# A change to a kernel

A Trainium2 kernel in raw Bass. Each change is traced through the code before it is run; then its result is given, and at the end why.

## The inputs

From the reference program:

~~~python
D_MODEL = 1024
BATCH = 1
SEQ = 256
DEPTH = 2
HEAD_DIM = 64
N_HEADS_DIFF = 4
N_HEADS_DIL = 6
N_HEADS_MOBA = 6
N_HEADS_MIX = N_HEADS_DIFF + N_HEADS_DIL + N_HEADS_MOBA
MIX_WIDTH = N_HEADS_MIX * HEAD_DIM
DIFF_HALF = HEAD_DIM // 2
ROPE_THETA = 500000.0
ROPE_FRACTION = 4
DILATED_PAIRS = ((128, 1), (512, 4), (2048, 16))
MOBA_BLOCK = 256
MOBA_TOPK = 3
MOBA_Q_CHUNK = 64
Q_BLOCK = 128
MEM_LEN = 256
N_HEADS_MEM = 4
MEM_WIDTH = N_HEADS_MEM * HEAD_DIM
D_FF = -(-(8 * D_MODEL) // (3 * 256)) * 256
EPS = 1e-6
kernel_name = "hymba_style_diff_dilated_moba_hybrid"
_drawn_inputs = setup_inputs
def setup_inputs(seed: int = 0) -> dict:
    key = jax.random.key(seed)
    ks = iter(jax.random.split(key, 40))
    def nrm(shape, scale):
        return jax.random.normal(next(ks), shape, dtype=jnp.float32) * scale
    def gain(shape):
        return 1.0 + nrm(shape, 0.02)
    L = DEPTH
    return {
        "x": nrm((BATCH, SEQ, D_MODEL), 1.0),
        "mem": nrm((BATCH, MEM_LEN, D_MODEL), 1.0),
        "positions": jnp.broadcast_to(jnp.arange(SEQ, dtype=jnp.int32)[None, :], (BATCH, SEQ)),
        "norm_mix": gain((L, D_MODEL)),
        "w_in": nrm((L, D_MODEL, 3 * MIX_WIDTH), D_MODEL ** -0.5),
        "qn_diff": gain((L, DIFF_HALF)),
        "kn_diff": gain((L, DIFF_HALF)),
        "lambda_q1": nrm((L, DIFF_HALF), 0.1),
        "lambda_k1": nrm((L, DIFF_HALF), 0.1),
        "lambda_q2": nrm((L, DIFF_HALF), 0.1),
        "lambda_k2": nrm((L, DIFF_HALF), 0.1),
        "subln_diff": gain((L, HEAD_DIM)),
        "qn_dil": gain((L, HEAD_DIM)),
        "kn_dil": gain((L, HEAD_DIM)),
        "qn_moba": gain((L, HEAD_DIM)),
        "kn_moba": gain((L, HEAD_DIM)),
        "w_out": nrm((L, MIX_WIDTH, D_MODEL), MIX_WIDTH ** -0.5),
        "norm_cross": gain((L, D_MODEL)),
        "norm_mem": gain((L, D_MODEL)),
        "w_mq": nrm((L, D_MODEL, MEM_WIDTH), D_MODEL ** -0.5),
        "w_mkv": nrm((L, D_MODEL, 2 * MEM_WIDTH), D_MODEL ** -0.5),
        "qn_mem": gain((L, HEAD_DIM)),
        "kn_mem": gain((L, HEAD_DIM)),
        "w_mo": nrm((L, MEM_WIDTH, D_MODEL), MEM_WIDTH ** -0.5),
        "norm_ffn": gain((L, D_MODEL)),
        "w_gate_up": nrm((L, D_MODEL, 2 * D_FF), D_MODEL ** -0.5),
        "w_down": nrm((L, D_FF, D_MODEL), D_FF ** -0.5),
    }
def setup_inputs(seed=0):
    import zlib
    import numpy as np
    out = dict(_drawn_inputs(seed))
    spreads = {}
    factors = {'norm_mix': 2.747,
     'qn_diff': 6.413,
     'kn_diff': 6.077,
     'lambda_q1': 8.0,
     'subln_diff': 4.376,
     'qn_dil': 8.0,
     'kn_dil': 8.0,
     'qn_moba': 8.0,
     'kn_moba': 8.0,
     'norm_cross': 8.0,
     'norm_mem': 8.0,
     'qn_mem': 8.0,
     'kn_mem': 8.0,
     'norm_ffn': 2.97}
    for name, (base, spread) in spreads.items():
        noise = np.random.default_rng([zlib.crc32(name.encode()), seed]).standard_normal(out[name].shape)
        drawn = base * np.exp(spread * noise) if base else spread * noise
        out[name] = __import__('jax').numpy.asarray(drawn.astype(out[name].dtype))
    for name, factor in factors.items():
        out[name] = (out[name] * factor).astype(out[name].dtype)
    return out
~~~

## The kernel

This version passes the check below. Parts that the changes do not touch are left out, as marked.

~~~python
import math
from contextlib import ExitStack
import numpy as np
import concourse.bass as bass
from concourse import mybir
P = 128
F32 = mybir.dt.float32
F32R = mybir.dt.float32r
I32 = mybir.dt.int32
ALU = mybir.AluOpType
ACT = mybir.ActivationFunctionType
AX_X = mybir.AxisListType.X
D = 1024
SEQ = 256
DEPTH = 2
# ... lines 16 to 20 left out
FF = 2816
EPS = 1e-6
THETA = 500000.0
T = SEQ // P
# ... lines 25 to 27 left out
FCH = FF // P
PAIRS = FCH // 2
RING = 3
U_QKV, U_MKV, U_OUT, U_MQ, U_MO, U_FFN = 0, 12, 14, 18, 20, 21
COLUMNS = (2, 0, 3, 1, 4, 5)
UNITS = U_FFN + 3 * PAIRS
FILLS = UNITS // RING
assert UNITS % RING == 0 and U_FFN % RING == 0
X_MIX, X_CROSS, X_FFN = range(3)
# ... lines 37 to 44 left out
ROT = (((2 * DIFF, 32, 4, 0, 0), (4, 64, 8, 4 * HD, 8)),
# ... lines 46 to 49 left out
        self.sem, self.per_layer = sem, per_layer
    def at(self, layer, k):
        return layer * self.per_layer + k
def trunk(nc, x, mem, positions, w, gains, consts, out):
    with ExitStack() as ctx:
        def sb(name, shape, dt=F32):
            return ctx.enter_context(nc.sbuf_tensor(name, shape, dt))
        def signal(name, per_layer=1):
            return Signal(ctx.enter_context(nc.semaphore(name)), per_layer)
        raw = [sb(f"raw{s}", [P, 2048]) for s in range(RING)]
        whi = [sb(f"whi{s}", [P, 2048], F32R) for s in range(RING)]
        wlo = [sb(f"wlo{s}", [P, 2048], F32R) for s in range(RING)]
        xs = sb("xs", [P, T, D])
        mem_sb = sb("mem_sb", [P, T, D])
        both = sb("both", [P, 2, KC, SEQ], F32R)
# ... lines 65 to 82 left out
        ahi = [sb(f"ahi{b}", [P, SEQ], F32R) for b in range(2)]
        alo = [sb(f"alo{b}", [P, SEQ], F32R) for b in range(2)]
# ... lines 85 to 87 left out
        small_gu = [qkv[:, 0, 1536 + 512 * b:2048 + 512 * b].rearrange("p (j n) -> p j n", j=2) for b in range(2)]
        gu = [qkv[:, 1, 512 + 512 * b:1024 + 512 * b].rearrange("p (j n) -> p j n", j=2) for b in range(2)]
# ... lines 90 to 123 left out
        rs = sb("rs", [P, 2, T])
# ... lines 125 to 136 left out
        ps = ctx.enter_context(nc.psum_tensor("ps", [P, 8, 512], F32))
# ... lines 138 to 161 left out
        s_out = signal("stored")
# ... lines 163 to 166 left out
        hi_done = [signal(f"hi_done{s}", FILLS) for s in range(RING)]
        lo_done = [signal(f"lo_done{s}", FILLS) for s in range(RING)]
        used = [signal(f"used{s}", FILLS) for s in range(RING)]
        summed = signal("summed", len(SUMS))
        x_new = signal("x_new", 3 * T * 2)
# ... lines 172 to 206 left out
        kmT_ps, kmT_out = signal("kmT_ps", 1), signal("kmT_out", 1)
        qmT_ps, qmT_out = signal("qmT_ps", T), signal("qmT_out", T)
        m_scores, m_max, m_probs = (signal(n, 4) for n in ("m_scores", "m_max", "m_probs"))
        m_pT_act, m_pT_dve = signal("m_pT_act", 1), signal("m_pT_dve", 3)
# ... lines 211 to 218 stand in the diff
        act_hi = signal("act_hi", FCH)
        act_lo = signal("act_lo", FCH)
        down_even = signal("down_even", PAIRS)
        root_in = signal("root_in")
# ... lines 223 to 227 left out
        def rotary(part, rot, scratch):
# ... lines 229 to 235 left out
            lo, hi = slice(0, half), slice(half, 2 * half)
            return v, cos, sin, m, lo, hi
        def heads_of_half(part, half):
            return qkv[:, :, part * D + 512 * half:part * D + 512 * half + 512]
        def dmas_before_ffn(s, upto=U_FFN):
            return sum(1 for u in range(upto) if u % RING == s)
        per_layer_dmas = [dmas_before_ffn(s) + PAIRS * (2 if s < 2 else 1) for s in range(RING)]
        def raw_level(layer, u, pair=0):
            s = u % RING
            if u < U_FFN:
# ... lines 246 to 249 left out
        def fill(u, pair=0):
            return u // RING + pair
        def used_before(layer, u, pair=0):
            return used[u % RING].at(layer, fill(u, pair))
        def used_after(layer, u, pair=0):
            return used[u % RING].at(layer, fill(u, pair) + 1)
        def row_gains(layer, u):
            if not U_MKV <= u < U_OUT:
                return [(slice(0, 2048 if u // 2 != U_MQ // 2 else 4 * MEM_W), None)]
            return [(slice(512 * k, 512 * k + 512), g_rows[:, layer, G_MEM, 4 * (u - U_MKV) + k:4 * (u - U_MKV) + k + 1])
# ... lines 260 to 270 left out
        def gu_banks(b, j):
            return ps[:, 2 * b:2 * b + 2, 256 * j:256 * j + 256]
        block = ctx.enter_context(nc.Block())
        @block.sync
        def _(sp):
            x_in = x.rearrange("b (t p) d -> p (b t) d", p=P)
            sp.dma_start(ident, consts["ident"]).then_inc(s_ident.sem, 16)
            sp.dma_start(xs[:, 0, :], x_in[:, 0, :]).then_inc(s_x[0].sem, 16)
            def load(layer, u, src, pair=0):
                s = u % RING
                if layer or u >= RING:
                    sp.wait_ge(hi_done[s].sem, hi_done[s].at(layer, fill(u, pair)))
                    sp.wait_ge(lo_done[s].sem, lo_done[s].at(layer, fill(u, pair)))
                for dst, part in src:
                    sp.dma_start(dst, part).then_inc(raw_in[s].sem, 16)
            def view(u, k):
                return raw[u % RING][:].rearrange("p (k n) -> p k n", k=k)
            for layer in range(DEPTH):
# ... lines 289 to 295 left out
                for i, c in enumerate(COLUMNS):
                    for h in range(2):
                        u = U_QKV + 2 * i + h
                        if layer == u == 0:
                            for k in range(4):
                                sp.dma_start(view(0, 4)[:, k, :], w_in[:, k, 512 * c:512 * c + 512]).then_inc(s_first[k].sem, 16)
                            sp.dma_start(xs[:, 1, :], x_in[:, 1, :]).then_inc(s_x[1].sem, 16)
                            continue
# ... lines 304 to 310 left out
                for h in range(2):
                    u = U_MQ + h
                    load(layer, u, [(raw[u % RING][:, 0:1024].rearrange("p (k n) -> p k n", k=4),
                                     w_mq[:, 4 * h:4 * h + 4, :])])
                load(layer, U_MO, [(view(U_MO, 2), w_mo)])
                with sp.Fori(0, PAIRS) as i:
                    for b in range(2):
                        u = U_FFN + b
                        dst = raw[u % RING][:].rearrange("p (k j n) -> p k j n", k=KC, j=2)
                        load(layer, u, [(dst[:, :, j, :], w_gu[:, :, j, bass.ds(i * 256 + b * 128, 128)])
                                        for j in range(2)], i)
                    u = U_FFN + 2
                    load(layer, u, [(view(u, 2), w_down[:, bass.ds(i * 2, 2), :])], i)
            out_rows = out.rearrange("b (t p) d -> p (b t) d", p=P)
            for t in range(T):
                for c in range(2):
                    cols = slice(512 * c, 512 * c + 512)
                    sp.wait_ge(x_new.sem, x_new.at(DEPTH - 1, 8 + 2 * t + c + 1))
                    sp.dma_start(out_rows[:, t, cols], xs[:, t, cols]).then_inc(s_out.sem, 16)
            sp.wait_ge(s_out.sem, 16 * 2 * T)
        @block.gpsimd
        def _(pool):
            mem_rows = mem.rearrange("b (t p) d -> p (b t) d", p=P)
            with nc.allow_non_contiguous_dma(reason="256 positions"):
                pool.dma_start(pos_i[:], positions.rearrange("b (t p) -> p (b t)", p=P)).then_inc(s_pos.sem, 16)
            pool.dma_start(g_rot[:].rearrange("p l e n -> p (l e n)"),
                           gains["rot"].to_broadcast((P, DEPTH * 2 * NROT))).then_inc(s_rot.sem, 16)
            pool.dma_start(g_col[:].rearrange("p l e n -> p (l e n)"), consts["g_col"]).then_inc(s_rot.sem, 16)
# ... lines 339 to 343 left out
            def angles():
# ... lines 345 to 352 left out
                for i, quarter in ((0, 0.25), (1, 0.0)):
                    ins = pool.tensor_scalar(turns[:, i], ang[:, i], 1.0 / (2.0 * math.pi), quarter, ALU.mult, ALU.add)
                link(ins)
                link(pool.tensor_scalar(turns, turns, magic, None, ALU.add))
                link(pool.tensor_scalar(turns, turns, -magic, None, ALU.add))
                flat = ang.rearrange("p i t f -> p (i t f)")
                for n, part in enumerate(TWO_PI):
# ... lines 360 to 362 left out
                for n in range(len(TWO_PI)):
                    link(pool.tensor_tensor(flat, flat, two_pi[n], ALU.add))
                link(pool.tensor_scalar(ang[:, 0], ang[:, 0], math.pi / 2, None, ALU.add))
                pool.tensor_scalar(ang, ang, 3.1415925, -3.1415925, ALU.min, ALU.max).then_inc(s_cs.sem, 1)
            angles()
            def split_lo(layer, u, n=2048):
                s = u % RING
                pool.wait_ge(hi_done[s].sem, hi_done[s].at(layer, fill(u) + 1))
                pool.tensor_tensor(wlo[s][:, 0:n], raw[s][:, 0:n], whi[s][:, 0:n].bitcast(F32), ALU.subtract)\
                    .then_inc(lo_done[s].sem, 1)
# ... lines 373 to 384 left out
            for layer in range(DEPTH):
# ... lines 386 to 398 left out
                def rope_q(half):
                    for n in range(2):
# ... lines 401 to 405 left out
                        v, cos, sin, m, lo, hi = rotary(0, ROT[half][kind], rope)
# ... lines 407 to 433 left out
                if layer + 1 < DEPTH:
                    pool.wait_ge(x_new.sem, x_new.at(layer, 8 + 1))
                    split_lo(layer + 1, 1)
        @block.scalar
        def _(act):
            act.dma_start(g_rows[:].rearrange("p l g k -> p (l g k)"), consts["g_rows"]).then_inc(s_rows.sem, 16)
            act.dma_start(freqs[:], consts["freqs"]).then_inc(s_freq.sem, 16)
            def split_hi(layer, u, pair=0):
                s = u % RING
                if layer == 0 and u == 0:
                    for k in (2, 3):
                        cols = slice(512 * k, 512 * k + 512)
                        act.wait_ge(s_first[k].sem, 16)
                        ins = act.activation(whi[s][:, cols], raw[s][:, cols], ACT.Copy)
                        ins.then_inc((first_hi if k < 3 else hi_done[s]).sem, 1)
                    return
                act.wait_ge(raw_in[s].sem, raw_level(layer, u, pair))
                if layer or u >= RING:
                    act.wait_ge(used[s].sem, used_before(layer, u, pair))
                if layer == 0 and u == 1:
                    for k in range(4):
                        cols = slice(512 * k, 512 * k + 512)
                        ins = act.activation(whi[s][:, cols], raw[s][:, cols], ACT.Copy)
                        ins.then_inc((second_hi if k < 3 else hi_done[s]).sem, 1)
# ... lines 458 to 463 left out
                ins.then_inc(hi_done[s].sem, 1)
            def x_hi(layer, b, q):
# ... lines 466 to 468 left out
                for k in range(4):
                    c, tok, gain = chunk_of_x(layer, b, q, k)
                    ins = act.activation(thi[:, c, tok], ps[:, X_BANKS[b][q], k * P:(k + 1) * P], ACT.Copy, scale=gain)
                ins.then_inc(t_hi.sem, 1)
            def mem_hi(q):
                act.wait_ge(m_ps.sem, q + 1)
                act.activation(quarter(mhi, q), bank_as_chunks(MEM_BANKS[q]), ACT.Copy).then_inc(m_hi.sem, 1)
            def squares_of_x(layer, n, t):
                if layer == 0 and n == 0:
                    act.wait_ge(s_x[t].sem, 16)
                else:
                    act.wait_ge(x_new.sem, x_level(layer, n, 2 * t + 1))
# ... lines 481 to 484 left out
            for layer in range(DEPTH):
# ... lines 486 to 492 left out
                if layer == 0:
                    act.dma_start(table[:], consts["table"]).then_inc(s_table.sem, 16)
                    act.dma_start(small[:].rearrange("p l n -> p (l n)"),
                                  gains["small"].to_broadcast((P, DEPTH * N_SMALL))).then_inc(s_small.sem, 16)
# ... lines 497 to 500 left out
                def chunk_out(i, t):
                    if t == 0:
                        act.wait_ge(tile_done.sem, tile_done.at(layer, i + 1))
                    else:
                        act.wait_ge(used[(2 * i + 1) % RING].sem, used_after(layer, 2 * i + 1))
# ... lines 506 to 508 left out
                    act.activation(qkv[:, t, 512 * c:512 * c + 512], ps[:, proj_bank(i, t), :], ACT.Copy,
                                   scale=rs[:, 0, t:t + 1]).then_inc(proj_out.sem, 1)
# ... lines 511 to 537 left out
                def probT_out(m):
# ... lines 539 to 541 left out
                    act.activation(probT[m % 3], ps[:, 2, 0:384], ACT.Copy).then_inc(pT_out.sem, 1)
# ... lines 543 to 548 left out
                def heads_hi(e):
# ... lines 550 to 553 left out
                    act.activation(hhi[:, H_CHUNKS[e]:H_CHUNKS[e] + 2, :].rearrange("p k n -> p (k n)"), ps[:, H_BANKS[e], :],
                                   ACT.Copy).then_inc(h_hi.sem, 1)
                def mkv_tile(t):
                    if t == 0:
                        act.wait_ge(tile_done.sem, tile_done.at(layer, NCHUNK + 1))
                    else:
                        act.wait_ge(used[(U_MKV + 1) % RING].sem, used_after(layer, U_MKV + 1))
# ... lines 561 to 620 left out
                def query_out(t):
                    if t == 0:
                        act.wait_ge(mq_sum.sem, mq_sum.at(layer, 1))
                    else:
                        act.wait_ge(used[(U_MQ + 1) % RING].sem, used_after(layer, U_MQ + 1))
                    act.activation(qm[:, t, :], ps[:, QM_BANKS[t], 0:MEM_W], ACT.Copy).then_inc(mq_out.sem, 1)
                def queryT_out(t):
                    act.wait_ge(qmT_ps.sem, qmT_ps.at(layer, t + 1))
                    act.activation(qmT[:, :, t * P:(t + 1) * P], ps[:, MEM_T_BANKS[t], 0:SEQ].rearrange("p (j n) -> p j n", j=2),
                                   ACT.Copy).then_inc(qmT_out.sem, 1)
# ... lines 631 to 647 left out
                act.activation(m_probT[0], ps[:, M_PT_BANKS[0], :], ACT.Copy).then_inc(m_pT_act.sem, 1)
# ... lines 649 to 652 left out
                def heads_of_memory_hi(t):
                    act.wait_ge(omT_ps.sem, omT_ps.at(layer, t + 1))
                    act.activation(thi[:, 4:6, t * P:(t + 1) * P],
                                   ps[:, MEM_T_BANKS[t], SEQ:2 * SEQ].rearrange("p (j n) -> p j n", j=2), ACT.Copy)\
                        .then_inc(om_hi.sem, 1)
                heads_of_memory_hi(0)
                split_hi(layer, U_FFN)
                split_hi(layer, U_FFN + 1)
# ... lines 661 to 665 left out
                split_hi(layer, U_FFN + 2)
                def small_step(pair, b):
                    act.wait_ge(used[(U_FFN + b) % RING].sem, used_after(layer, U_FFN + b, pair))
                    if not_first(pair):
                        act.wait_ge(gu_done.sem, gu_done.at(layer, pair * 2 + b - 1))
                    act.activation(small_gu[b], gu_banks(b, 1), ACT.Copy).then_inc(small_out.sem, 1)
# ... lines 672 to 676 left out
                small_step(0, 0)
                silu_step(0, 0)
                split_hi(layer, U_FFN, 1)
                small_step(0, 1)
                silu_step(0, 1)
                split_hi(layer, U_FFN + 1, 1)
                with act.Fori(1, PAIRS - 1) as i:
                    small_step(i, 0)
                    silu_step(i, 0)
                    split_hi(layer, U_FFN + 2, i)
                    split_hi(layer, U_FFN, i + 1)
                    small_step(i, 1)
                    silu_step(i, 1)
                    split_hi(layer, U_FFN + 1, i + 1)
                small_step(PAIRS - 1, 0)
                silu_step(PAIRS - 1, 0)
# ... lines 693 to 700 stand in the diff
        def _(dve):
            links = [0]
            def link(ins):
                links[0] += 1
                ins.then_inc(dve_chain.sem, 1)
                dve.wait_ge(dve_chain.sem, links[0])
            def split_lo(layer, u, pair=0):
                s = u % RING
                dve.wait_ge(hi_done[s].sem, hi_done[s].at(layer, fill(u, pair) + 1))
                for cols, gain in row_gains(layer, u):
                    hi = whi[s][:, cols].bitcast(F32)
                    if gain is None:
                        ins = dve.tensor_tensor(wlo[s][:, cols], raw[s][:, cols], hi, ALU.subtract)
                    else:
                        ins = dve.scalar_tensor_tensor(wlo[s][:, cols], raw[s][:, cols], gain, hi, ALU.mult, ALU.subtract)
                ins.then_inc(lo_done[s].sem, 1)
            def rsqrt(n):
                v, h, y, t = (a[:, 0:n] for a in (nv, nh, ny, nt))
                dve.tensor_scalar(h, v, -0.5, None, ALU.mult)
                link(dve.tensor_scalar(y.bitcast(I32), v.bitcast(I32), -0.5, 1597463007.0, ALU.mult, ALU.add))
                for _ in range(3):
                    link(dve.tensor_tensor(t, y, h, ALU.mult))
                    link(dve.tensor_tensor(t, t, y, ALU.mult))
                    link(dve.scalar_tensor_tensor(y, t, 1.5, y, ALU.add, ALU.mult))
            def minus_rsqrt(n, out):
                v, h, y, t = (a[:, 0:n] for a in (nv, nh, ny, nt))
                dve.tensor_scalar(h, v, 0.5, None, ALU.mult)
                link(dve.tensor_scalar(y.bitcast(I32), v.bitcast(I32), -0.5, 1597463007.0, ALU.mult, ALU.add))
                for step in range(3):
                    link(dve.tensor_tensor(t, y, h, ALU.mult))
                    link(dve.tensor_tensor(t, t, y, ALU.mult))
                    if step < 2:
                        link(dve.scalar_tensor_tensor(y, t, -1.5, y, ALU.add, ALU.mult))
                    else:
                        link(dve.scalar_tensor_tensor(out, t.rearrange("p (t g) -> p t g", t=T), -1.5,
                                                      y.rearrange("p (t g) -> p t g", t=T), ALU.add, ALU.mult))
            def mean_eps(dst, sums, width):
                link(dve.tensor_scalar(dst, sums, 1.0 / width, EPS, ALU.mult, ALU.add))
# ... lines 739 to 747 left out
            def take_roots_of_x(layer, n):
                take_root()
                dve.tensor_copy(rs[:, n, :], ny[:, 0:T]).then_inc(rs_ready.sem, 1)
            def x_lo(layer, b, q):
                dve.wait_ge(t_hi.sem, t_hi.at(layer, 4 * b + place_of_x(b, q) + 1))
                for k in range(4):
                    c, tok, gain = chunk_of_x(layer, b, q, k)
                    ins = dve.scalar_tensor_tensor(tlo[:, c, tok], ps[:, X_BANKS[b][q], k * P:(k + 1) * P], gain,
                                                   thi[:, c, tok].bitcast(F32), ALU.mult, ALU.subtract)
                ins.then_inc(t_lo.sem, 1)
            def mem_lo_part(q):
                dve.wait_ge(m_hi.sem, q + 1)
                dve.tensor_tensor(quarter(mlo, q), bank_as_chunks(MEM_BANKS[q]), quarter(mhi, q).bitcast(F32),
                                  ALU.subtract).then_inc(m_lo.sem, 1)
# ... lines 762 to 765 left out
            def add_to_x(layer, stage, t, bank, scale=None, columns=(0, 1)):
                for c in columns:
                    if (stage, t, c) in SUMS:
                        dve.wait_ge(summed.sem, summed.at(layer, SUMS.index((stage, t, c)) + 1))
                    else:
                        unit = ((U_OUT + 2 + c,), (U_MO,), (U_FFN + 2, PAIRS - 1))[stage]
                        dve.wait_ge(used[unit[0] % RING].sem, used_after(layer, *unit))
                    cols = slice(512 * c, 512 * c + 512)
                    if scale is None:
                        ins = dve.tensor_tensor(xs[:, t, cols], ps[:, bank(t, c), :], xs[:, t, cols], ALU.add)
                    else:
                        ins = dve.scalar_tensor_tensor(xs[:, t, cols], ps[:, bank(t, c), :], scale[:, t:t + 1],
                                                       xs[:, t, cols], ALU.mult, ALU.add)
                    ins.then_inc(x_new.sem, 1)
# ... lines 780 to 799 left out
            for layer in range(DEPTH):
                if layer == 0:
                    for k in range(2):
                        cols = slice(512 * k, 512 * k + 512)
                        dve.wait_ge(s_first[k].sem, 16)
                        dve.tensor_copy(whi[0][:, cols], raw[0][:, cols]).then_inc(first_hi_dve.sem, 1)
                    x_lo(layer, X_MIX, 0)
                    for k in range(4):
                        cols = slice(512 * k, 512 * k + 512)
# ... lines 809 to 812 left out
                        else:
                            dve.wait_ge(hi_done[0].sem, 1)
                        ins = dve.tensor_tensor(wlo[0][:, cols], raw[0][:, cols], whi[0][:, cols].bitcast(F32), ALU.subtract)
                    ins.then_inc(lo_done[0].sem, 1)
# ... lines 817 to 824 left out
                def reduce_squares(e):
# ... lines 826 to 828 left out
                    dve.tensor_reduce(g32[:, part, :, 0:512 // w], sqc[:].rearrange("p t (g w) -> p t g w", w=w), AX_X,
                                      ALU.add).then_inc(reduced.sem, 1)
# ... lines 831 to 876 left out
                def rope_k(half):
                    dve.wait_ge(s_tab.sem, s_tab.at(layer, 1))
                    dve.wait_ge(scaled.sem, scaled.at(layer, 2 * half + 1))
                    for i, rot in enumerate(ROT[half]):
                        v, cos, sin, m, lo, hi = rotary(1, rot, rope_dve)
# ... lines 882 to 932 left out
                def variance(squares, done):
                    dve.wait_ge(squares[0].sem, squares[0].at(layer, 1))
                    link(dve.tensor_reduce(h_sums[:], squares[1], AX_X, ALU.add))
                    dve.tensor_scalar(h_var[:], h_sums[:], 1.0 / HD, EPS, ALU.mult, ALU.add).then_inc(done.sem, 1)
# ... lines 937 to 951 left out
                def add_out0(c, t):
                    if t == 0:
                        dve.wait_ge(out0_done.sem, out0_done.at(layer, c + 1))
                    else:
                        dve.wait_ge(used[(U_OUT + c) % RING].sem, used_after(layer, U_OUT + c))
                    cols = slice(512 * c, 512 * c + 512)
# ... lines 958 to 1013 left out
                def squares_of_second_tile():
                    dve.wait_ge(x_new.sem, x_new.at(layer, 4))
# ... lines 1016 to 1049 left out
                def mem_lo(t):
                    dve.wait_ge(om_hi.sem, om_hi.at(layer, t + 1))
                    tok = slice(t * P, (t + 1) * P)
                    dve.tensor_tensor(tlo[:, 4:6, tok], ps[:, MEM_T_BANKS[t], SEQ:2 * SEQ].rearrange("p (j n) -> p j n", j=2),
                                      thi[:, 4:6, tok].bitcast(F32), ALU.subtract).then_inc(om_lo.sem, 1)
                add_out(0, (0, 1))
                for q in range(2):
                    x_lo(layer, X_CROSS, q)
                split_lo(layer, U_MQ)
                add_out(1, (0,))
                split_lo(layer, U_MQ + 1)
                x_lo(layer, X_CROSS, 2)
# ... lines 1062 to 1065 left out
                x_lo(layer, X_CROSS, 3)
# ... lines 1067 to 1083 left out
                for t in range(T):
                    add_to_x(layer, 1, t, lambda t, c: 2 * t + c)
                for q in FFN_ORDER:
                    x_lo(layer, X_FFN, q)
# ... lines 1088 to 1090 left out
                for t in range(T):
                    ins = dve.tensor_scalar(rs_diag[:, t * P:(t + 1) * P], ident, rs[:, 1, t:t + 1], None, ALU.mult)
                ins.then_inc(diag_ready.sem, 1)
                split_lo(layer, U_FFN + 2)
                dve.wait_ge(row_ps.sem, row_ps.at(layer, 1))
                dve.tensor_copy(rs_row, ps[:, 4, 0:SEQ]).then_inc(row_out.sem, 1)
                dve.wait_ge(row_out.sem, row_out.at(layer, 1))
# ... lines 1098 to 1110 stand in the diff
                    if not_first(pair):
                        if b == 0:
                            dve.wait_ge(down_even.sem, down_even.at(layer, pair))
                        else:
                            dve.wait_ge(used[(U_FFN + 2) % RING].sem, used_after(layer, U_FFN + 2, pair - 1))
                    dve.tensor_copy(ahi[b][:], act_f[b]).then_inc(act_hi.sem, 1)
                    dve.wait_ge(act_hi.sem, act_hi.at(layer, f + 1))
                    dve.tensor_tensor(alo[b][:], act_f[b], ahi[b][:].bitcast(F32), ALU.subtract)\
# ... lines 1119 to 1121 left out
                split_lo(layer, U_FFN, 1)
                gate_step(0, 1)
                glu_step(0, 1)
                split_lo(layer, U_FFN + 1, 1)
                with dve.Fori(1, PAIRS - 1) as i:
                    gate_step(i, 0)
                    glu_step(i, 0)
                    split_lo(layer, U_FFN + 2, i)
                    split_lo(layer, U_FFN, i + 1)
                    gate_step(i, 1)
                    glu_step(i, 1)
                    split_lo(layer, U_FFN + 1, i + 1)
                gate_step(PAIRS - 1, 0)
                glu_step(PAIRS - 1, 0)
# ... lines 1136 to 1148 stand in the diff
                t, h = divmod(q, 2)
                if layer == 0 and b == X_MIX:
                    pe.wait_ge(s_x[t].sem, 16)
                else:
                    pe.wait_ge(x_new.sem, x_level(layer, b, q))
                for k in range(4):
                    ins = pe.transpose(ps[:, X_BANKS[b][q], k * P:(k + 1) * P],
                                       xs[:, t, (4 * h + k) * P:(4 * h + k + 1) * P], ident)
                ins.then_inc(t_ps.sem, 1)
            def products(layer, u, tiles, acc, chunks=4, k0=0, first=False, last=False, built=None, done=True, cols=512):
                s = u % RING
                pe.wait_ge(hi_done[s].sem, hi_done[s].at(layer, fill(u) + 1))
                n = min(cols, 512)
                if built is not None:
                    pe.wait_ge(built[0].sem, built[0].at(layer, built[2]))
                parts = [(thi, whi), (tlo, whi), (thi, wlo)]
                for part, (x_part, w_part) in enumerate(parts):
                    if x_part is tlo and built is not None:
                        pe.wait_ge(built[1].sem, built[1].at(layer, built[2]))
                    if w_part is wlo:
                        pe.wait_ge(lo_done[s].sem, lo_done[s].at(layer, fill(u) + 1))
                    for k in range(chunks):
                        for t in tiles:
                            for c in range(cols // n):
                                a = k * cols + c * n
                                ins = pe.matmul(acc(t, c), x_part[:, k0 + k, t * P:(t + 1) * P], w_part[s][:, a:a + n],
                                                start=first and k == 0 and part == 0,
                                                stop=last and k == chunks - 1 and part == 2)
                if done:
                    ins.then_inc(used[s].sem, 1)
                return ins
            def warm_up(n, bank=7):
                for _ in range(n):
                    pe.matmul(ps[:, bank, 0:P], ones[:], ones[:], start=True, stop=True)
            pe.wait_ge(s_ones.sem, 1)
# ... lines 1184 to 1190 stand in the diff
                def piece(u, t, part, acc, k0, first, last, sources=(thi, tlo), split=None):
                    s = u % RING
                    hi, lo = sources
                    if layer == 0 and u < 2:
                        x_part, w_part = ((hi, whi), (lo, whi), (hi, wlo))[part]
                    else:
                        x_part, w_part = ((hi, whi), (hi, wlo), (lo, whi))[part]
                    first_piece = layer == u == t == part == 0
                    second = layer == t == part == 0 and u == 1
                    if part == 0 and not first_piece and not second:
                        pe.wait_ge(hi_done[s].sem, hi_done[s].at(layer, fill(u) + 1))
                    if w_part is wlo:
                        pe.wait_ge(lo_done[s].sem, lo_done[s].at(layer, fill(u) + 1))
                    if split is not None:
                        if part == 0:
                            pe.wait_ge(split[0].sem, split[0].at(layer, split[2]))
                        if x_part is lo:
                            pe.wait_ge(split[1].sem, split[1].at(layer, split[2]))
                    for k in range(4):
# ... lines 1210 to 1217 left out
                        elif first_piece or second:
                            pe.wait_ge(hi_done[s].sem, 1)
                        ins = pe.matmul(ps[:, acc, :], x_part[:, k0 + k, t * P:(t + 1) * P],
                                        w_part[s][:, 512 * k:512 * k + 512],
                                        start=first and k == 0 and part == 0, stop=last and k == 3 and part == 2)
                    if t == 1 and part == 2:
                        ins.then_inc(used[s].sem, 1)
                    return ins
                def proj_piece(i, h, t, part):
                    if h == part == 0 and T * i + t >= 3:
                        pe.wait_ge(proj_out.sem, proj_out.at(layer, T * i + t - 2))
                    ins = piece(2 * i + h, t, part, proj_bank(i, t), 4 * h, h == 0, h == 1,
                                split=(t_hi, t_lo, 4 * X_MIX + 2 * t + h + 1) if i == 0 else None)
# ... lines 1231 to 1260 left out
                def out1_half(c, t, part, half):
# ... lines 1262 to 1264 left out
                    if half == part == 0:
                        pe.wait_ge(hi_done[s].sem, hi_done[s].at(layer, fill(U_OUT + 2 + c) + 1))
# ... lines 1267 to 1274 left out
                    if w_part is wlo:
                        pe.wait_ge(lo_done[s].sem, lo_done[s].at(layer, fill(U_OUT + 2 + c) + 1))
# ... lines 1277 to 1279 left out
                    if t == 1 and part == 2 and half == 1:
                        ins.then_inc(used[s].sem, 1)
# ... lines 1282 to 1431 left out
                def query(t, h):
# ... lines 1433 to 1435 left out
                    if t == 1:
                        ins.then_inc(used[(U_MQ + h) % RING].sem, 1)
# ... lines 1438 to 1470 left out
                def output(t, columns, parts):
                    s = U_MO % RING
                    final = (1, 2)[t]
                    if t == 0:
                        pe.wait_ge(hi_done[s].sem, hi_done[s].at(layer, fill(U_MO) + 1))
                    pe.wait_ge(om_hi.sem, om_hi.at(layer, t + 1))
                    tok = slice(t * P, (t + 1) * P)
                    for c in columns:
                        for part in parts:
                            x_part, w_part = ((thi, whi), (thi, wlo), (tlo, whi))[part]
                            if t == c == 0 and part == 1:
                                pe.wait_ge(lo_done[s].sem, lo_done[s].at(layer, fill(U_MO) + 1))
# ... lines 1483 to 1492 left out
                        else:
                            ins.then_inc(used[s].sem, 1)
# ... lines 1495 to 1506 left out
                build_x(layer, X_CROSS, 3)
# ... lines 1508 to 1529 left out
                build_x(layer, X_FFN, 0)
                output(1, (1,), (0,))
                build_x(layer, X_FFN, 2)
                build_x(layer, X_FFN, 1)
                output(1, (1,), (1, 2))
                def gate_up(pair, b):
                    s = (U_FFN + b) % RING
                    pe.wait_ge(hi_done[s].sem, hi_done[s].at(layer, fill(U_FFN + b, pair) + 1))
                    if not_first(pair):
                        pe.wait_ge(gu_done.sem, gu_done.at(layer, pair * 2 + b - 1))
                        for j in range(2):
                            bank = 2 * b + j
                            for k in range(KC):
                                a = (2 * k + j) * P
                                pe.matmul(ps[:, bank, :], whi[s][:, a:a + P], both[:, :, k, :], start=(k == 0), stop=False)
                            if j == 0:
                                pe.wait_ge(lo_done[s].sem, lo_done[s].at(layer, fill(U_FFN + b, pair) + 1))
                            for k in range(KC):
# ... lines 1548 to 1553 stand in the diff
                    steps = ((0, halves[0]), (1, halves[0]), (0, halves[1]), (1, halves[1]), (2, range(KC)))
                    for part, chunks in steps if b == 0 else ((part, range(KC)) for part in range(3)):
                        if part == 0 and b == 0:
                            pe.wait_ge(t_hi.sem, t_hi.at(layer, 4 * X_FFN + 2 + 2 * (chunks[0] > 0)))
                        if part == 1:
                            pe.wait_ge(lo_done[s].sem, lo_done[s].at(layer, fill(U_FFN + b, pair) + 1))
                        if part == 2 and b == 0:
                            pe.wait_ge(t_lo.sem, t_lo.at(layer, 4 * X_FFN + 4))
                        w_part, x_part = ((whi, thi), (wlo, thi), (whi, tlo))[part]
                        for j in range(2):
                            acc = ps[:, 2 * b + j, 0:256] if part < 2 else ps[:, 2 * b + j, 256:512]
                            for k in chunks:
                                a = (2 * k + j) * P
                                ins = pe.matmul(acc, w_part[s][:, a:a + P], x_part[:, k, :],
                                                start=(k == 0 and part != 1), stop=(k == KC - 1 and part > 0))
                        if b == part == 0 and chunks[0] == 0:
                            build_x(layer, X_FFN, 3)
                    ins.then_inc(used[s].sem, 1)
                def down(pair, b, first=False, last=False):
                    s = (U_FFN + 2) % RING
                    if b == 0:
                        pe.wait_ge(lo_done[s].sem, lo_done[s].at(layer, fill(U_FFN + 2, pair) + 1))
                    pe.wait_ge(act_lo.sem, act_lo.at(layer, pair * 2 + b + 1))
                    for t in range(T):
                        for c in range(2):
# ... lines 1579 to 1584 stand in the diff
                            if last and (2, t, c) in SUMS:
                                ins.then_inc(summed.sem, 1)
                    ins.then_inc((down_even.sem, used[s].sem)[b], 1)
                gate_up(0, 0)
                pe.wait_ge(diag_ready.sem, diag_ready.at(layer, 1))
# ... lines 1590 to 1600 stand in the diff
WARM = (8, 3)
QK_CHUNKS = (0, 1, 2, 3)
CHAIN_AT = (14, 26, 45, 53)
QKT_AT = (30, 43, 58, 72)
S_AT = (45, 47, 55, 61, 67, 70, 73, 78, 83, 86)
T_AT = (54, 57, 64, 69, 71, 72, 76, 77, 79, 80, 84, 85, 87, 90, 91, 92)
V_AT = (64, 69, 69, 71, 77, 77, 79, 79, 83, 83, 88, 88, 92, 92, 97, 97)
V_CHUNKS = (4, 5)
SUMS = [(0, 0, 0), (0, 0, 1), (1, 0, 0), (1, 0, 1), (1, 1, 0), (2, 0, 0), (2, 0, 1), (2, 1, 0)]
SUB_AT = 76
MEM_AT = (19, 20, 21, 22)
MEM_SQ_AT = 22
HB_AT = (79, 81, 91)
KM_AT = 92
N_BUILD = 1
N_AT = (69, 70, 72, 74, 76, 78, 81, 82, 85, 86, 89, 90)
# ... lines 1617 to 1620 left out
X_BANKS = {X_MIX: (0, 1, 2, 3), X_CROSS: (0, 1, 2, 3), X_FFN: (6, 7, 4, 5)}
# ... lines 1622 to 1634 left out
def pv_place(m):
    return (3, (m % 8) * HD) if m < 12 else (0, (m - 12) * HD)
def proj_bank(i, t):
    return PROJ_BANKS[(T * i + t) % 3]
N_SMALL = 3 * HD + 4 * 32
# ... lines 1640 to 1645 stand in the diff
    parts, left = [], 2.0 * math.pi
    for bits in (5, 13, 21):
        c = math.floor(left * 2.0 ** bits) / 2.0 ** bits
        parts.append(c)
        left -= c
    return parts + [left]
TWO_PI = split_two_pi()
def mask_table():
# ... lines 1654 to 1659 left out
    for kind, c in enumerate(count):
# ... lines 1661 to 1670 left out
def kernel(**inputs):
# ... lines 1672 to 1682 left out
    def unrotated(kind):
        cols = []
        for n, half in zip(kinds, (4, 8, 8)):
            a = np.array(inputs[f"{kind}_{n}"])
            a[:, 0:2 * half] = 1.0
            cols.append(np.tile(a, (1, P // a.shape[1])))
        return np.stack(cols, axis=2)
# ... lines 1690 to 1706 left out
~~~

## The check

Each version is built for the chip and then run in the instruction-level simulator with its race detector on. The run must end, and the outputs must be finite and agree with the reference within bounds. A version can fail by a data race, a semaphore race, a deadlock, NaN or inf, wrong values, a read of memory that it has not written, or a refusal by the build. The simulator fills memory that was never written with NaN and refuses most reads of bytes that still belong to an earlier tile.

## Change 1, to the kernel above

~~~diff
--- before.py
+++ after.py
@@ -211,8 +211,9 @@
         m_pT_ps, m_pv = (signal(n, 4) for n in ("m_pT_ps", "m_pv"))
         om_ready, omT_ps, om_hi, om_lo = (signal(n, T) for n in ("om_ready", "omT_ps", "om_hi", "om_lo"))
         diag_ready, row_ps, row_out = (signal(n, 1) for n in ("diag_ready", "row_ps", "row_out"))
-        small_out = signal("small_out", FCH)
-        gu_done = signal("gu_done", FCH)
+        gate_half = signal("gate_half")
+        small_out = signal("small_out", FCH + 1)
+        gu_done = signal("gu_done", FCH + 1)
         gate_done = signal("gate_done", FCH)
         silu_done = signal("silu_done", FCH)
         glu = signal("glu", FCH)
@@ -693,8 +694,16 @@
                 split_hi(layer, U_FFN + 2, PAIRS - 1)
                 if layer + 1 < DEPTH:
                     split_hi(layer + 1, 0)
-                small_step(PAIRS - 1, 1)
+                def small_half(j):
+                    if j == 0:
+                        act.wait_ge(gate_half.sem, gate_half.at(layer, 1))
+                        act.wait_ge(gu_done.sem, gu_done.at(layer, FCH - 2))
+                    else:
+                        act.wait_ge(used[(U_FFN + 1) % RING].sem, used_after(layer, U_FFN + 1, PAIRS - 1))
+                    act.activation(small_gu[1][:, j, :], ps[:, 2 + j, 256:512], ACT.Copy).then_inc(small_out.sem, 1)
+                small_half(0)
                 silu_step(PAIRS - 1, 1)
+                small_half(1)
                 if layer + 1 < DEPTH:
                     split_hi(layer + 1, 1)
         @block.vector
@@ -1098,13 +1107,22 @@
                 def gate_step(pair, b):
                     f = pair * 2 + b
                     dve.wait_ge(small_out.sem, small_out.at(layer, f + 1))
-                    dve.tensor_tensor(gu[b], gu_banks(b, 0), small_gu[b], ALU.add).then_inc(gu_done.sem, 1)
+                    if last_chunk(pair, b):
+                        dve.tensor_tensor(gu[1][:, 0, :], ps[:, 2, 0:256], small_gu[1][:, 0, :], ALU.add)\
+                           .then_inc(gu_done.sem, 1)
+                    else:
+                        dve.tensor_tensor(gu[b], gu_banks(b, 0), small_gu[b], ALU.add).then_inc(gu_done.sem, 1)
                     dve.wait_ge(gu_done.sem, gu_done.at(layer, f + 1))
                     if not_first(pair):
                         dve.wait_ge(silu_done.sem, silu_done.at(layer, pair * 2 + b - 1))
                     dve.tensor_tensor(gate_n[b], gu[b][:, 0, :], rs_row, ALU.mult).then_inc(gate_done.sem, 1)
                 def glu_step(pair, b):
                     f = pair * 2 + b
+                    if last_chunk(pair, b):
+                        dve.wait_ge(small_out.sem, small_out.at(layer, FCH + 1))
+                        dve.tensor_tensor(gu[1][:, 1, :], ps[:, 3, 0:256], small_gu[1][:, 1, :], ALU.add)\
+                           .then_inc(gu_done.sem, 1)
+                        dve.wait_ge(gu_done.sem, gu_done.at(layer, FCH + 1))
                     dve.wait_ge(silu_done.sem, silu_done.at(layer, f + 1))
                     dve.tensor_tensor(act_f[b], gu[b][:, 1, :], silu_g[b], ALU.mult).then_inc(glu.sem, 1)
                     dve.wait_ge(glu.sem, glu.at(layer, f + 1))
@@ -1136,13 +1154,21 @@
                 split_lo(layer, U_FFN + 2, PAIRS - 1)
                 gate_step(PAIRS - 1, 1)
                 glu_step(PAIRS - 1, 1)
+                def add_down(t):
+                    add_to_x(layer, 2, t, lambda t, c: 4 + 2 * c + t, rs[:, 1, :])
+                def split_next(a, b):
+                    dve.wait_ge(hi_done[0].sem, hi_done[0].at(layer + 1, 1))
+                    return dve.tensor_tensor(wlo[0][:, a:b], raw[0][:, a:b], whi[0][:, a:b].bitcast(F32), ALU.subtract)
                 if layer + 1 < DEPTH:
-                    split_lo(layer + 1, 0)
-                for t in range(T):
-                    add_to_x(layer, 2, t, lambda t, c: 4 + 2 * c + t, rs[:, 1, :])
-                    if layer + 1 < DEPTH and t == 0:
-                        for q in range(2):
-                            x_lo(layer + 1, X_MIX, q)
+                    split_next(0, 1024)
+                    add_down(0)
+                    split_next(1024, 2048).then_inc(lo_done[0].sem, 1)
+                    x_lo(layer + 1, X_MIX, 0)
+                    add_down(1)
+                    x_lo(layer + 1, X_MIX, 1)
+                else:
+                    for t in range(T):
+                        add_down(t)
         @block.tensor
         def _(pe):
             def build_x(layer, b, q):
@@ -1184,7 +1210,7 @@
             warm_up(WARM[0])
             pe.wait_ge(s_ident.sem, 16)
             for layer in range(DEPTH):
-                for q in range(2):
+                for q in range(2) if layer == 0 else (1,):
                     build_x(layer, X_MIX, q)
                 if layer == 0:
                     warm_up(WARM[1])
@@ -1548,6 +1574,8 @@
                                 a = (2 * k + j) * P
                                 ins = pe.matmul(ps[:, bank, 0:256], wlo[s][:, a:a + P], thi[:, k, :], start=False,
                                                 stop=(k == KC - 1))
+                            if j == 0 and last_chunk(pair, b):
+                                ins.then_inc(gate_half.sem, 1)
                         ins.then_inc(used[s].sem, 1)
                         return
                     halves = (range(0, 4), range(4, KC))
@@ -1579,6 +1607,8 @@
                             a = b * D + c * 512
                             acc = ps[:, 4 + 2 * c + t, :]
                             tok = slice(t * P, (t + 1) * P)
+                            if last and layer + 1 < DEPTH and t == c == 1:
+                                build_x(layer + 1, X_MIX, 0)
                             pe.matmul(acc, ahi[b][:, tok], whi[s][:, a:a + 512], start=first, stop=False)
                             pe.matmul(acc, ahi[b][:, tok], wlo[s][:, a:a + 512], start=False, stop=False)
                             ins = pe.matmul(acc, alo[b][:, tok], whi[s][:, a:a + 512], start=False, stop=last)
@@ -1590,11 +1620,15 @@
                 pe.matmul(ps[:, 4, 0:SEQ], ones[:], rs_diag, start=True, stop=True).then_inc(row_ps.sem, 1)
                 gate_up(0, 1)
                 down(0, 0, first=True)
-                with pe.Fori(1, PAIRS) as i:
+                with pe.Fori(1, PAIRS - 1) as i:
                     gate_up(i, 0)
                     down(i - 1, 1)
                     gate_up(i, 1)
                     down(i, 0)
+                gate_up(PAIRS - 1, 0)
+                down(PAIRS - 2, 1)
+                gate_up(PAIRS - 1, 1)
+                down(PAIRS - 1, 0)
                 down(PAIRS - 1, 1, last=True)
 FILLERS = 12 * (NCHUNK + 1) + 9
 OUT1_EARLY = ((0, 0), (1, 0), (0, 1))
@@ -1640,6 +1674,8 @@
 N_TABLE = 6 * P
 def not_first(pair):
     return not isinstance(pair, int) or pair > 0
+def last_chunk(pair, b):
+    return isinstance(pair, int) and pair == PAIRS - 1 and b == 1
 def lam_init(layer):
     return 0.8 - 0.6 * math.exp(-0.3 * layer)
 def split_two_pi():
~~~

### Trace

1. The hunks, with FCH = 22, PAIRS = 11, RING = 3, U_FFN = 21, FILLS = 54/3 = 18.
- New signal `gate_half` (1 per layer); `small_out` and `gu_done` go to 23 per layer.
- ACT: `small_step(10,1)` becomes `small_half(0)`, `silu_step(10,1)`, `small_half(1)`; these read columns 256:512 of banks 2 and 3 and write `small_gu[1]`.
- DVE `gate_step`: for the last chunk, only bank 2 columns 0:256 go into `gu[1][:,0,:]`.
- DVE `glu_step`: for the last chunk, an added sum from bank 3 into `gu[1][:,1,:]`.
- DVE tail: `split_lo(layer+1,0)` is cut in two around `add_down(0)`; `x_lo` q=1 moves after `add_down(1)`.
- PE layer head: layer 1 builds only q=1.
- PE `gate_up`: `gate_half` increments after the j=0 group of the last chunk.
- PE `down`: `build_x(layer+1, X_MIX, 0)` is inserted before tile t=c=1 (bank 0).
- PE loop: pair 10 is peeled.
- Helper `last_chunk`.

2. Counts per layer. `small_out`: chunks f=0..20 give 21, the two halves give 22 and 23. This matches FCH+1. `gu_done`: `gate_step` gives 22 and `glu_step(10,1)` gives the 23rd. `gate_half`: one increment, because `gate_up(10,1)` is now called with an int. Inside `Fori` the pair is not an int, so `last_chunk` is false. Layer 1 bases are 23, 23 and 1, applied by `at`. DVE waits `small_out` at f+1 = 22 in `gate_step(10,1)`, met by `small_half(0)`, and at 23 in `glu_step`, met by `small_half(1)`. Each semaphore has one incrementing engine.

3. Peeled loop. `Fori(1, 10)` runs i=1..9, followed by `gate_up(10,0)`, `down(9,1)`, `gate_up(10,1)`, `down(10,0)`, `down(10,1,last=True)`. This is the old instruction sequence. `not_first(10)` is true, so the same branch of `gate_up` is taken.

4. `small_half(0)` reads bank 2 while PE writes bank 3: is there a collision? In `gate_up`, `bank = 2*b + j`, so j=0 is bank 2 and j=1 is bank 3. `gate_half` rides on the last matmul into bank 2, with `stop=(k == KC-1)`. The Trainium skill, page PSUM, states that matmuls complete in program order, so bank 2 is final at that increment. The next PE write to bank 2 is in layer 1. The j=1 group opens with `start=(k == 0)` in bank 3, which clears bits only in that bank. The banks differ, so ACT's read of bank 2 and DVE's later read (after `small_out` 22) run clear of PE. In the j=1 case `ins.then_inc(used...)` sits on the last matmul of j=1, a different instruction from the one carrying `gate_half`.

5. The changed wait: `gu_done.at(layer, FCH - 2)` = 20. The old `small_step(10,1)` waited `pair*2 + b - 1` = 20. The previous reader of `small_gu[1]` is `gate_step(9,1)`, f=19, whose increment is the 20th. The constant is right. `small_half(1)` follows on the same queue, so that wait has also passed for the j=1 half.

6. `small_half(1)` reads bank 3 after `used_after(layer, 22, 10)` on `used[1]`, fill 7+10+1 = 18, the increment closing `gate_up(10,1)`. It writes `small_gu[1][:,1,:]`, and DVE's `gate_step` reads `small_gu[1][:,0,:]`, which are disjoint bytes. DVE reads bank 2 after `small_out` 22, and reads bank 3 only after `small_out` 23. ACT and DVE therefore never share a bank unordered.

7. New DVE write `gu[1][:,1,:]` in `glu_step(10,1)`. The earlier reader is the multiply of `glu_step(9,1)`, followed by `dve.wait_ge(glu.sem, ...f+1)`. The new reader follows `wait_ge(gu_done, 23)`. In `gate_step`, the wait at f+1 = 22 covers the write of `gu[1][:,0,:]`. Operands: one PSUM input, fp32, shapes [128,256] on all three, which is legal on VectorE.

8. Deadlock among the halves? ACT order: `small_half(0)`, `silu_step(10,1)`, `small_half(1)`. The body of `silu_step` is left out; DVE's `gate_step(10,1)` raises `gate_done` needing only `small_out` 22 and `silu_done` 20. `used[1]` at 18 needs `gu_done` 20 and `lo_done[1]` from `split_lo(layer, U_FFN+1, 10)` in loop trip i=9. DVE `glu_step(10,1)` needs `small_out` 23 and `silu_done` 22, both reachable. ACT's earlier `split_hi(layer+1, 0)` needs `used[0]` at 18 from `gate_up(10,0)`, as before. No cycle forms.

9. The inserted `build_x(1, X_MIX, 0)`. It waits `x_new` at `x_level(1, X_MIX, 0)`. `x_level` is left out. It reads `xs[:,0,0:512]`, written by `add_to_x` stage 2, t=0, c=0, increment 9 of layer 0. In the passing code `x_lo` for q=0 and q=1 ran on DVE before `add_to_x` t=1, so those levels are at most 10. Increments 9 and 10 wait `summed` for (2,0,0) and (2,0,1), both in SUMS and both raised by PE before t=c=1. DVE's path to `add_down(0)` is `glu_step(10,1)`, then `split_next(0,1024)`, which needs `hi_done[0]` at 19 from ACT's `split_hi(1,0)`. None of these needs the matmuls of tile (1,1), so the wait is met.

10. Bank 0 at that transpose. `X_BANKS[X_MIX][0]` = 0. The last readers are `small_step(10,0)` on ACT and `gate_step(10,0)` on DVE; the DVE one waited for the ACT one and completed (`gu_done` 21) before the `x_new` increments PE waits on. The accumulators are `4 + 2*c + t`, banks 4, 6, 5, 7. The open group for (1,1) is in bank 7, and a transpose into bank 0 leaves its bits alone. `ins` in `down` is a separate local and is assigned after the call. `t_ps` order stays q=0, q=1, and the count per layer is unchanged provided `t_ps` levels are cumulative through `at`.

11. Does an earlier `t_ps` let `x_hi(1, X_MIX, 0)` overwrite `thi` too soon? The last readers of `thi` and `both` are the matmuls of `gate_up(10,1)`, which precede the transposes on PE. `down` reads `ahi`, `alo`, `whi[2]` and `wlo[2]` only. The waits of `x_hi` are left out; the in-order completion covers `thi`.

12. `split_next`. It waits `hi_done[0].at(layer+1, 1)`, equal to `fill(0)+1` of the removed `split_lo`. `row_gains` for u=0 gives columns 0:2048 with no gain, so the two halves cover the same range. The first half has no increment; `lo_done[0]` rides on the second half. Between them stand the two `add_to_x` instructions. The Trainium skill, page PSUM, states that VectorE's queue is strict FIFO, and the passing `split_lo` and `x_lo` signal several writes by the last one. The two halves write disjoint bytes. The overwrite of `wlo[0]` is ordered through `hi_done[0]`, which followed `used[0]` 18. The count stays one.

13. New DVE tail order: `x_lo(1,0)`, `add_down(1)`, `x_lo(1,1)`. `x_lo(1,0)` waits `t_hi` through `place_of_x`, which is left out; in the old order q=0 came first as well. It needs only the inserted build. `add_down(1)` needs `summed` (2,1,0) and `used[2]` 18, raised after PE passes the build wait. `x_lo(1,1)` needs PE's q=1 build, which needs increment 10. ACT's `split_hi(1,1)` needs `used[1]` 18. DVE reads bank 0 while PE writes banks 7 and 1, which are distinct. The `x_new` order 9, 10, 11, 12 is kept, so the Pool wait at 9 and the stores are unaffected.

14. Weighing. Counts balance, no wait cycle appears in the printed lines, and every moved PSUM access is ordered. The riskiest new access is ACT's read of bank 2 during the j=1 matmuls, closed by `act.wait_ge(gate_half.sem, gate_half.at(layer, 1))` and `bank = 2 * b + j`. Next is the transpose into bank 0, closed by the `x_new` wait. Residual doubt lies in the omitted ACT layer head and `silu_step`. The forecast is a pass.

Verdict before the run: it passes the check (chance of passing: 80 in 100).

### Result

The version passed the check. It also gave the right result on a Trainium2 chip.

## Why change 1 passed

A near version failed with a data race:

~~~text
PsumBankConflict: PSUM bank conflict (core 0): DVE READ(ps) and the earlier PE WRITE(ps) both use PSUM bank 7, partitions 0-31, and nothing orders them: the earlier instruction is PE instruction #3572 and engine DVE is only synchronized with PE instructions through #3569.
Prior Instruction I-5440 :  PE Matmult out=[dt.float32@ps_set+3840:[[4096, 128], [1, 256]]] in=[dt.float32r@whi2_set+1792:[[2048, 128], [1, 256]], dt.float32r@alo1_set+128:[[256, 128], [1, 128]]] start_tensor_calc=False stop_tensor_calc=True tile_size=(128, 128) tile_position=(0, 0)  update:S[used2]++1
[cut]
~~~

From that version to this one (the hunks that bear on the fault; 3 others are left out):

~~~diff
--- before.py
+++ after.py
@@ -1167,14 +1168,6 @@
                     x_lo(layer + 1, X_MIX, 1)
                 else:
-                    add_down(0)
-                    add_to_x(layer, 2, 1, lambda t, c: 4 + 2 * c + t, rs[:, 1, :], columns=(0,))
-                    for n in range(2):
-                        cols = slice(512 + 256 * n, 768 + 256 * n)
-                        if n == 0:
-                            dve.wait_ge(tail_half.sem, 1)
-                        else:
-                            dve.wait_ge(used[(U_FFN + 2) % RING].sem, used_after(layer, U_FFN + 2, PAIRS - 1))
-                        dve.scalar_tensor_tensor(xs[:, 1, cols], ps[:, 7, 256 * n:256 * n + 256], rs[:, 1, 1:2],
-                                                 xs[:, 1, cols], ALU.mult, ALU.add).then_inc(x_new.sem, 1)
+                    for t in range(T):
+                        add_down(t)
         @block.tensor
         def _(pe):
@@ -1615,17 +1608,6 @@
                             acc = ps[:, 4 + 2 * c + t, :]
                             tok = slice(t * P, (t + 1) * P)
-                            if last and t == c == 1:
-                                if layer + 1 < DEPTH:
-                                    build_x(layer + 1, X_MIX, 0)
-                                else:
-                                    for n in range(2):
-                                        part = ps[:, 7, 256 * n:256 * n + 256]
-                                        hi, lo = (m[s][:, a + 256 * n:a + 256 * n + 256] for m in (whi, wlo))
-                                        pe.matmul(part, ahi[b][:, tok], hi, start=False, stop=False)
-                                        pe.matmul(part, ahi[b][:, tok], lo, start=False, stop=False)
-                                        ins = pe.matmul(part, alo[b][:, tok], hi, start=False, stop=n == 1)
-                                        if n == 0:
-                                            ins.then_inc(tail_half.sem, 1)
-                                    continue
+                            if last and layer + 1 < DEPTH and t == c == 1:
+                                build_x(layer + 1, X_MIX, 0)
                             pe.matmul(acc, ahi[b][:, tok], whi[s][:, a:a + 512], start=first, stop=False)
                             pe.matmul(acc, ahi[b][:, tok], wlo[s][:, a:a + 512], start=False, stop=False)
~~~

The exposed places are early PSUM reads while PE still writes. The deciding rule is in the Trainium skill, page PSUM: two engines on one bank × quadrant collide even at disjoint columns. The message agrees.

The early read added here respects it. With `bank = 2 * b + j`, `small_half(0)` reads bank 2 after `gate_half`, which rides on the last j=0 matmul, while PE goes on in bank 3.

The near version split inside bank 7. DVE read `ps[:, 7, 256 * n:256 * n + 256]` for n=0 after `dve.wait_ge(tail_half.sem, 1)`, while the three n=1 matmuls still wrote that bank. The message's write starts at `ps_set+3840` = 7·512 + 256, reads `whi2_set+1792` = 1024 + 512 + 256, and updates `used2`, so #3572 is the last n=1 matmul. #3569 lies three instructions earlier, where `tail_half` is raised. The message cuts the DVE instruction; it is likely the n=0 read.

In the passing version `add_down(1)` reads bank 7 whole. (2,1,1) is not in `SUMS`, so `add_to_x` waits `used[unit[0] % RING]` at `used_after(layer, *unit)`: `used[2]` at 18, then 36, raised by the last matmul into bank 7. The near version on the chip: not run.

The trace in hindsight. Steps 4 and 6 decided it by keeping the early reads on banks PE had finished; step 13 named the `used[2]` 18 wait that guards bank 7, without ranking it as a risk.

Step 13 says `summed` (2,1,0) and `used[2]` 18 are "raised after PE passes the build wait". That holds for `used[2]` alone; `summed` (2,1,0) is raised at t=1, c=0, before the build at t=c=1.

Step 13's "needs only the inserted build" omits ACT's `x_hi`, which raises `t_hi`.

Steps 8, 9, 10, 11 and 13 rested on left-out lines (`silu_step`, `x_level`, the `t_ps` waits, `place_of_x`). The simulator pass and the correct chip result settle those doubts for these runs.

To carry over. When a change starts a PSUM read early by signalling part-way through a run of matmuls, compute the bank of the early read and of every matmul after the signal. A split by bank (2 against 3) is safe; a split by columns of one bank on the same partitions is a conflict.
